# A change to a kernel

A Trainium2 kernel in Tile. Each change is traced through the code before it is run; then its result is given, and at the end why.

## The inputs

From the reference program:

~~~python
D_MODEL = 1024
BATCH = 1
SEQ = 256
DEPTH = 1
D_MIX = D_MODEL
GLA_HEADS = 4
GLA_DV = (D_MIX // 2) // GLA_HEADS
GLA_DK = GLA_DV // 2
GLA_LOWRANK = 16
GLA_TAU = 16.0
GLA_CHUNK = 16
ATT_HEADS = 8
ATT_HD = (D_MIX - GLA_HEADS * GLA_DV) // ATT_HEADS
DILATIONS = ((128, 1), (512, 4), (2048, 16))
ATT_BLOCK = 128
N_GROUPS = 4
EXPERTS_PER_GROUP = 8
N_EXPERTS = N_GROUPS * EXPERTS_PER_GROUP
TOP_K = 2
D_FF_EXPERT = 512
MOE_BLOCK = 128
EPS = 1e-6
GLA_QK = GLA_HEADS * GLA_DK
GLA_V = GLA_HEADS * GLA_DV
ATT_W = ATT_HEADS * ATT_HD
IN_SIZES = (GLA_QK, GLA_QK, GLA_V, GLA_V, GLA_LOWRANK, ATT_W, ATT_W, ATT_W)
IN_SPLITS = tuple(sum(IN_SIZES[:i + 1]) for i in range(len(IN_SIZES) - 1))
IN_COLS = sum(IN_SIZES)
DEPTH_2 = 2
CHUNK = 64
N_MEM = 256
D_MIX_2 = D_MODEL
D_A = D_MIX_2 // 2
D_B = D_MIX_2 - D_A
HGRN_KDIM = 128
HGRN_HEADS = D_A // HGRN_KDIM
HGRN_VDIM = D_A // HGRN_HEADS
POOL_WINDOWS = (2, 4, 8, 16)
POOL_GROUPS = len(POOL_WINDOWS)
XA_HEADS = 4
def setup_inputs(seed=0):
    out = dict(first_inputs(seed))
    for name, value in second_inputs(seed + 1).items():
        if name != "x":
            out[name + "_2"] = value
    return out
def setup_inputs(seed=0):
    import zlib
    import numpy as np
    out = dict(_drawn_inputs(seed))
    spreads = {}
    factors = {'router_group_b': 4.086, 'xa_norm_2': 4.474, 'mem_norm_2': 3.061}
    for name, (base, spread) in spreads.items():
        noise = np.random.default_rng([zlib.crc32(name.encode()), seed]).standard_normal(out[name].shape)
        drawn = base * np.exp(spread * noise) if base else spread * noise
        out[name] = jnp.asarray(drawn.astype(out[name].dtype))
    for name, factor in factors.items():
        out[name] = (out[name] * factor).astype(out[name].dtype)
    return out
~~~

## The kernel

This version passes the check below. Parts that the changes do not touch are left out, as marked.

~~~python
import itertools
from contextlib import ExitStack
import numpy as np
import concourse.bass as bass
import concourse.tile as tile
from concourse import mybir
F32 = mybir.dt.float32
F32R = mybir.dt.float32r
I32 = mybir.dt.int32
U32 = mybir.dt.uint32
AF = mybir.ActivationFunctionType
ALU = mybir.AluOpType
AX = mybir.AxisListType
PSUM = bass.MemoryType.PSUM
EPS = 1e-6
FC = 11
NEG = -1.0e30
def const_arrays():
# ... lines 19 to 22 left out
    for l in range(7):
        hs = 1 << l
        left = np.array([blk * 2 * hs + r for blk in range(64 // hs) for r in range(hs)])
        msk.append(f((a // (2 * hs) == left[None] // (2 * hs)) & (a % (2 * hs) < hs)))
# ... lines 27 to 31 left out
    inv = np.stack([1.0 / np.minimum(t[:16] + 1, w) for w in (2, 4, 8, 16)]).reshape(1, 64)
    io = np.concatenate([np.arange(32), np.arange(4), np.arange(8)]).reshape(1, 44)
    rep = lambda r: np.repeat(r, 128, 0).astype(np.float32)
    return {
# ... lines 36 to 38 left out
        "c_moe": np.concatenate([f(a < b), np.ones((128, 128)), rep(io)], 1).astype(np.float32),
        "c_inv": rep(inv),
    }
def slabs_k(w, cols):
    w = w[:, cols] if cols is not None else w
    k, n = w.shape
    return np.ascontiguousarray(
        w.reshape(k // 512, 4, 128, n // 512, 512).transpose(3, 0, 2, 1, 4)).reshape(-1, 128, 2048)
def slabs_t(w, cols):
    w = w[:, cols] if cols is not None else w
    return np.ascontiguousarray(w.reshape(8, 128, -1, 256).transpose(2, 1, 0, 3)).reshape(-1, 128, 2048)
def pack(inp):
    g = lambda n: np.asarray(inp[n])
    o = dict(const_arrays())
    o["x"] = g("x").reshape(256, 1024)
    w = g("w_in")[0]
    r = np.arange
    o["w_glr"] = np.ascontiguousarray(w[:, 1536:1552].reshape(8, 128, 16).transpose(1, 0, 2))
# ... lines 57 to 62 left out
    o["rows"] = np.stack([
# ... lines 64 to 66 left out
        + [g("final_norm_2")]
        + [np.concatenate([g("hgrn_norm_2")[l]] * 2) for l in range(2)]
        + [np.concatenate([g("gla_norm_g")[0]] * 8)])
    o["w_rt"] = np.ascontiguousarray(np.concatenate(
        [g("router_group_w")[0], g("router_expert_w")[0]], 1).reshape(8, 128, 36).transpose(1, 0, 2))
# ... lines 72 to 78 stand in the diff
    o["s_kv"] = np.stack([slabs_k(kv[l], None) for l in range(2)])
    for l in range(2):
        st = []
        def ffn(n):
            a = np.concatenate([g(n + "_w1_2")[l].reshape(8, 128, 2 * FC, 128),
                                g(n + "_w3_2")[l].reshape(8, 128, 2 * FC, 128)], -1)
            a = a.transpose(2, 1, 0, 3).reshape(FC, 2, 128, 2048)
            b = g(n + "_w2_2")[l].reshape(FC, 2, 128, 1024).transpose(0, 2, 1, 3).reshape(FC, 128, 2048)
# ... lines 87 to 90 left out
        st.append(ffn("ffn1"))
# ... lines 92 to 94 left out
        st.append(slabs_k(g("w_out_2")[l], None))
        st.append(slabs_k(g("xa_wq_2")[l], None))
        st.append(slabs_k(g("xa_wo_2")[l], None))
        st.append(ffn("ffn2"))
        o[f"s_l{l}"] = np.concatenate(st)
    o["lb"] = np.ascontiguousarray(g("lb_logits_2").reshape(2, 4, 128).transpose(2, 0, 1))
    o["pool_w"] = np.ascontiguousarray(g("pool_w_2").transpose(0, 2, 1, 3))
    o["pool_s"] = np.ascontiguousarray(g("pool_scale_2").reshape(2, 4, 128).transpose(0, 2, 1))
    return o
R_N1, R_N2, R_NF = 0, 1, 2
R_L = lambda l, i: 3 + 5 * l + i
R_FIN, R_HL, R_GLA = 13, 14, 16
class Prog:
    def __init__(self, tc, io, ctx):
        self.tc, self.nc, self.io = tc, tc.nc, io
        self.const = ctx.enter_context(tc.tile_pool(name="const", bufs=1))
        self.wp = ctx.enter_context(tc.tile_pool(name="wp", bufs=1))
        self.ap = ctx.enter_context(tc.tile_pool(name="ap", bufs=2))
        self.ps = ctx.enter_context(tc.tile_pool(name="ps", bufs=1, space=PSUM))
        self.dr = ctx.enter_context(tc.tile_pool(name="dr", bufs=1, space=bass.MemoryType.DRAM))
        self.start()
    def mm(self, name="mm"):
        return self.ps.tile([128, 512], F32, name=name, bufs={"mm": 2, "tp": 2, "ac": 4}[name])
    def sb(self, cols, name, bufs=2, dt=F32):
        pool = self.ap if name in ("xn", "ms", "rs") else self.pool
        return pool.tile([128, cols], dt, name=name, bufs=bufs)
    def tmp(self, cols=512):
        return self.ap.tile([128, 576], F32, name="tmp", bufs=self.TMP)[:, :cols]
    def tmp3(self, a, b):
        return self.tmp(a * b).rearrange("p (a b) -> p a b", b=b)
    def bcast_row(self, r, lo=0, hi=1024, name="grow", bufs=1, pool=None):
        t = (pool or self.ap).tile([128, hi - lo], F32, name=name, bufs=bufs)
        self.nc.sync.dma_start(t, self.io["rows"][r:r + 1, lo:hi].to_broadcast([128, hi - lo]))
        return t
    def start(self):
        nc, io, const = self.nc, self.io, self.const
        self.x = []
        for b in range(2):
            xt = const.tile([128, 1024], F32, name=f"x{b}")
            nc.sync.dma_start(xt, io["x"][128 * b:128 * b + 128])
            self.x.append(xt)
        self.id = const.tile([128, 128], F32, name="id")
        nc.sync.dma_start(self.id, io["c_id"])
        self.mhalf = const.tile([128, 8], F32, name="mhalf")
        nc.vector.memset(self.mhalf, -0.5)
        self.msk = const.tile([128, 7, 64], F32, name="msk")
        self.xT = [const.tile([128, 2, 8, 128], F32R, name=f"xT{n}") for n in "hl"]
        self.ms = [None, None]
# ... lines 143 to 145 left out
    RAW, HL, TMP, R2 = 3, 4, 6, 1
    ring = ["raw", "whi", "wlo"] * 3 + ["r2", "whi", "wlo"]
    ri = 0
    M4 = 7
    def slab(self, src):
        nc = self.nc
        raw = self.wp.tile([128, 2048], F32, name="raw", bufs=self.RAW)
        nc.sync.dma_start(raw, src)
        hi = self.wp.tile([128, 2048], F32R, name="whi", bufs=self.HL)
        lo = self.wp.tile([128, 2048], F32R, name="wlo", bufs=self.HL)
        for s in (slice(0, 1024), slice(1024, 2048)):
            nc.scalar.copy(hi[:, s], raw[:, s])
            nc.vector.tensor_sub(lo[:, s], raw[:, s], hi[:, s].bitcast(F32))
        return hi, lo
# ... lines 160 to 165 left out
    def xb(self, b):
        return [t[:, b] for t in self.xT]
    def chunk(self, out, xt, slabs):
        for k in range(8):
            hi, lo = slabs[k // 4]
            s = slice(512 * (k % 4), 512 * (k % 4) + 512)
# ... lines 172 to 199 left out
    def rsqrt(self, r):
        self.nc.gpsimd.tensor_tensor(r, r, self.mhalf[:, :r.shape[1]], op=ALU.pow)
    def square(self, b, n):
        if n == 0:
            self.ms[b] = (self.sb(8, "ms", 4), self.sb(1024, "xn"))
        ms, xn = self.ms[b]
        h = slice(512 * n, 512 * n + 512)
        self.nc.scalar.activation(xn[:, h], self.x[b][:, h], AF.Square, accum_out=ms[:, n:n + 1])
    def add(self, b, n, p, scale=None):
# ... lines 209 to 214 left out
    def norm(self, b, grow, out=None):
        nc = self.nc
        ms, xn = self.ms[b]
        nc.vector.tensor_scalar(ms[:, 2:3], ms[:, 0:1], ms[:, 1:2], 1.0 / 1024, op0=ALU.add, op1=ALU.mult)
        nc.vector.tensor_scalar(ms[:, 3:4], ms[:, 2:3], EPS, None, op0=ALU.add)
        self.rsqrt(ms[:, 3:4])
        xn = xn if out is None else out
        for n in range(2):
            h = slice(512 * n, 512 * n + 512)
            nc.vector.scalar_tensor_tensor(xn[:, h], self.x[b][:, h], ms[:, 3:4], grow[:, h], op0=ALU.mult, op1=ALU.mult)
        return xn
    def transpose4(self, src, n=4):
        tp = self.mm("tp")
        for i in range(n):
            self.nc.tensor.transpose(tp[:, 128 * i:128 * i + 128], src[:, 128 * i:128 * i + 128], self.id)
        return tp[:, :128 * n].rearrange("p (a b) -> p a b", b=128)
    def to_xt(self, b, src, k0):
        self.split(self.transpose4(src), self.xT[0][:, b, k0:k0 + 4, :], self.xT[1][:, b, k0:k0 + 4, :])
    def norm_xt(self, b, grow):
        xn = self.norm(b, grow)
        for g in range(2):
            self.to_xt(b, xn[:, 512 * g:512 * g + 512], 4 * g)
    def scores(self, kt, qt, hd, np_, n):
        nc = self.nc
        res = []
        for e in range(128 // hd):
            s = self.mm("ac")
            for p in range(np_):
                nc.tensor.matmul(s[:, p * n:p * n + n].rearrange("p (a b) -> p a b", b=qt.shape[-1]), kt[hd * e:hd * e + hd, p, :],
                                 qt[hd * e:hd * e + hd, p], start=True, stop=True)
            res.append(s[:, :np_ * n].rearrange("p (a b) -> p a b", b=n))
        return res
    def decay_scores(self, f, kt, qt, hd, np_):
# ... lines 248 to 251 left out
        at = []
        for b in range(2):
            t = self.pool.tile([128, np_, ne, 128], F32, name="at", bufs=2)
            for e, s in enumerate(self.scores(kt[:, b], qt[:, b], hd, np_, 128)):
                nc.vector.tensor_mul(t[:, :, e, :], s, self.id[:, None, :].to_broadcast([128, np_, 128]))
            at.append(t)
# ... lines 258 to 260 left out
        for l in range(7):
            hs, nb = 1 << l, 64 >> l
            for b in range(2):
                for e, s in enumerate(self.scores(kt[:, b], v(qq[:, b], hs, 1), hd, np_, 64)):
# ... lines 265 to 268 left out
            for b in range(2):
                tb = lambda s: w[:, b, :, :, s, None].to_broadcast([128, np_, nb, hs])
                if l < 6 or b == 0:
                    kl = v(kt[:, b], hs, 0)
# ... lines 273 to 281 left out
        for e, s in enumerate(self.scores(kt[:, 0], qq[:, 1], hd, np_, 128)):
            nc.scalar.copy(ax[:, :, e, :], s)
        return [t.rearrange("p a e t -> p (a e) t") for t in at + [ax]]
    def apply_scores(self, at, v, b):
        nc = self.nc
        o = self.mm("ac")
# ... lines 288 to 293 left out
    def head_norm(self, o, gate):
        nc = self.nc
        ms = self.sb(4, "ms4", 4)
        t = self.tmp()
        for h in range(4):
            nc.scalar.activation(t[:, 128 * h:128 * h + 128], o[:, 128 * h:128 * h + 128], AF.Square,
                                 accum_out=ms[:, h:h + 1])
        r = self.sb(4, "r4", 4)
        nc.vector.tensor_scalar(r, ms, 1.0 / 128, EPS, op0=ALU.mult, op1=ALU.add)
        self.rsqrt(r)
        t3, o3 = (a.rearrange("p (a b) -> p a b", b=128) for a in (t, o))
        nc.vector.tensor_mul(t3, o3, r[:, 0:4, None].to_broadcast([128, 4, 128]))
        nc.vector.tensor_mul(t, t, gate)
        return t
    def silu_gate(self, g, grow):
        nc = self.nc
        t = self.sb(512, "gate")
# ... lines 311 to 317 stand in the diff
            for n in range(2):
                self.square(b, n)
            self.norm_xt(b, g1)
        nxt = iter(range(16))
        sl = lambda: [self.slab(io["s_t1"][next(nxt)]) for _ in range(2)]
# ... lines 323 to 334 left out
        grow = self.bcast_row(R_GLA, 0, 512, name="g512", pool=self.pool)
        z = self.mm()
# ... lines 337 to 341 left out
        z2 = self.mm("ac")
        for p in range(2):
            nc.tensor.matmul(z2[:, 256 * p:256 * p + 256], gw[:, 128 * p:128 * p + 128], zt, start=True, stop=True)
        t = self.tmp()
        nc.scalar.activation(t, z2, AF.Abs)
        nc.scalar.activation(t, t, AF.Exp, scale=-1.0)
        nc.scalar.activation(t, t, AF.Ln, bias=1.0)
# ... lines 349 to 354 stand in the diff
        nc.scalar.copy(kt, gk)
        at = self.decay_scores(f, kt, qt, 64, 2)
        aqk = []
        for i in range(2):
            t = self.pool.tile([128, 2, 4, 128], F32, name=f"aT{i}", bufs=1)
            for j, p in enumerate(self.proj_t(sl())):
                nc.scalar.copy(t[:, :, 2 * j:2 * j + 2, :], p)
            aqk.append(t)
        pts = [self.attention_weights(b, aqk, att_c) for b in range(2)]
        w = sl()
        gates = []
        for b in range(2):
# ... lines 367 to 372 stand in the diff
            self.to_xt(b, og, 0)
            self.to_xt(b, self.attention_out(b, pts[b], av), 4)
        self.project_out([sl(), sl()], then)
    def token_major(self, b, w, name):
        p = self.mm()
        self.chunk(p, self.xb(b), w)
        t = self.sb(512, name)
        self.nc.scalar.copy(t, p)
        return t
    def project_out(self, w, then):
        for b in range(2):
            for i in range(2):
                p = self.mm()
                self.chunk(p, self.xb(b), w[i])
                self.add(b, i, p)
            then(b)
    def attention_weights(self, b, aqk, c):
# ... lines 390 to 393 left out
        den = self.sb(8, "rden")
        pts = {}
        for p0 in range(0, 4, 2):
            ss = []
            for e in range(2):
                s = self.mm("ac")
                r = slice(64 * e, 64 * e + 64)
# ... lines 401 to 403 left out
                ss.append(s)
            for e, s in enumerate(ss):
                s3 = s[:, :2 * nk].rearrange("p (a b) -> p a b", b=nk)
                pr = self.tmp()
                pr3 = pr[:, :2 * nk].rearrange("p (a b) -> p a b", b=nk)
                nc.vector.tensor_add(pr3, s3, bias[:, None, :].to_broadcast([128, 2, nk]))
                mx = self.sb(4, "mx", 4)
                nc.vector.tensor_reduce(mx[:, 0:2], pr3, axis=AX.X, op=ALU.max)
                nc.vector.tensor_scalar(mx[:, 2:4], mx[:, 0:2], -0.125, None, op0=ALU.mult)
                for p in range(2):
                    h = 2 * (p0 + p) + e
# ... lines 415 to 422 stand in the diff
    def attention_out(self, b, pts, av):
        nc = self.nc
        pts, den = pts
        po = self.mm("ac")
# ... lines 427 to 433 left out
        o = self.tmp()
# ... lines 435 to 437 left out
    def ffn(self, slabs, then):
        nc = self.nc
        acc = [[self.mm("ac") for _ in range(2)] for _ in range(2)]
        def down(c, b, h, w):
            (hh, hl), (hi, lo) = h, w
            for k in range(2):
                for n in range(2):
                    q = slice(1024 * k + 512 * n, 1024 * k + 512 * n + 512)
# ... lines 446 to 448 left out
        for c in range(FC):
            hh, hl = (self.pool.tile([128, 2, 2, 128], F32R, name=n, bufs=2) for n in ("fhh", "fhl"))
            hs[c] = hh, hl
            if c < 2:
                w = [self.slab(next(slabs)) for _ in range(2)]
# ... lines 454 to 456 left out
                for b, c_ in ((0, 0), (0, 1), (1, 0), (1, 1)):
                    h = self.mm()
                    xh, xl = self.xb(b)
                    for m in range(2):
                        hi, lo = ws[-1 - c_][m]
                        for k in range(8):
                            s = slice(256 * k, 256 * k + 256)
                            self.mm3(h[:, 256 * m:256 * m + 256], (xh, xl), k, hi[:, s], lo[:, s], k == 0, k == 7)
                    sl = self.tmp(256)
# ... lines 466 to 470 left out
                ws[0] = self.slab(next(slabs))
                for b in range(2):
                    down(0, b, hs[0], ws[0])
            else:
                for m in range(2):
                    hi, lo = self.slab(next(slabs))
                    h = self.mm()
                    for s in range(2):
                        for k in range(8):
                            q = slice(256 * k + 128 * s, 256 * k + 128 * s + 128)
                            self.mm3t(h[:, 256 * s:256 * s + 256], k, hi[:, q], lo[:, q], k == 0, k == 7)
                    sl = self.tmp(256)
# ... lines 483 to 486 left out
                ws[c - 1] = self.slab(next(slabs))
# ... lines 488 to 490 left out
        ws[FC - 1] = self.slab(next(slabs))
        for b in range(2):
            for c in (FC - 2, FC - 1):
                down(c, b, hs[c], ws[c])
            for n in range(2):
                self.add(b, n, acc[b][n], 0.5)
            then(b)
    def mixer2(self, l, slabs, then):
        nc, io = self.nc, self.io
        sl = lambda: [self.slab(next(slabs)) for _ in range(2)]
        hg = self.bcast_row(R_HL + l, 0, 512, name="g512", pool=self.pool)
# ... lines 502 to 507 left out
        f, kt, qt = self.m4(4, 128), self.m4(4, 128), self.m4(4, 128)
        for j, p in enumerate(self.proj_t(sl())):
            h = slice(2 * j, 2 * j + 2)
            nc.scalar.activation(f[:, :, h, :], p, AF.Sigmoid)
            nc.scalar.activation(kt[:, :, h, :], p, AF.Sigmoid, scale=-1.0)
            if l:
                for m in range(2 * j, 2 * j + 2):
                    om, lb = (self.lb[:, i, m:m + 1] for i in range(2))
# ... lines 516 to 519 left out
        at = self.decay_scores(f, kt, qt, 128, 4)
# ... lines 521 to 523 left out
        for b in range(2):
            p = self.mm()
            self.chunk(p, self.xb(b), w)
            gates.append(self.silu_gate(p, hg))
# ... lines 528 to 530 left out
        for b in range(2):
# ... lines 532 to 536 left out
            for i in range(2):
                nc.scalar.copy(u[:, 2 * i:2 * i + 2, 16:144], ut[i][:, b])
            us.append(u)
            pp = self.tmp().rearrange("p (a b) -> p a b", b=128)
            prev, lo = u, 0
            for g in range(4):
# ... lines 543 to 546 left out
                nc.vector.scalar_tensor_tensor(pp[:, g], sm[:, g, 16:], 1.0 / (2 * d), u[:, g, 16:],
                                               op0=ALU.mult, op1=ALU.subtract)
# ... lines 549 to 552 left out
            y = self.mm("ac")
# ... lines 554 to 557 left out
            yt.append(ys)
        for b in range(2):
            self.split(yt[b], self.xT[0][:, b, 4:8, :], self.xT[1][:, b, 4:8, :])
            self.to_xt(b, self.head_norm(self.apply_scores(at, v, b), gates[b]), 0)
        self.project_out([sl(), sl()], then)
    def xattn(self, l, slabs, then):
        nc = self.nc
        sl = lambda: [self.slab(next(slabs)) for _ in range(2)]
        kts, vms = [], []
        for i in range(2):
            for src, dst in ((self.kv[l][0][:, 4 * i:4 * i + 4, :], kts), (self.kv[l][1][:, :, 512 * i:512 * i + 512], vms)):
# ... lines 569 to 571 left out
                dst.append(t)
        w = [sl(), sl()]
        for b in range(2):
            qt = self.pool.tile([128, 1024], F32, name="m4", bufs=self.M4).rearrange("p (a b) -> p a b", b=128)
            for i in range(2):
                p = self.mm()
                self.chunk(p, self.xb(b), w[i])
                s = self.tmp()
                nc.scalar.mul(s, p, 0.0625)
                nc.scalar.copy(qt[:, 4 * i:4 * i + 4, :], self.transpose4(s))
            for i in range(2):
                kt, vm = kts[i], vms[i]
                s = self.mm("ac")
                for h in range(2):
                    for d in range(2):
                        nc.tensor.matmul(s[:, 256 * h:256 * h + 256], qt[:, 4 * i + 2 * h + d, :],
                                         kt[:, 2 * h + d, :], start=d == 0, stop=d == 1)
                mx = self.sb(8, "mx", 4)
                s3 = s.rearrange("p (a b) -> p a b", b=256)
                nc.vector.tensor_reduce(mx[:, 0:2], s3, axis=AX.X, op=ALU.max, negate=True)
                pr = self.tmp()
                pr3 = pr.rearrange("p (a b) -> p a b", b=256)
                for h in range(2):
                    nc.scalar.activation(pr3[:, h], s3[:, h], AF.Exp, bias=mx[:, h:h + 1], accum_out=mx[:, 2 + h:3 + h])
                nc.vector.reciprocal(mx[:, 4:6], mx[:, 2:4])
                for h in range(2):
                    nc.vector.tensor_scalar(pr3[:, h], pr3[:, h], mx[:, 4 + h:5 + h], None, op0=ALU.mult)
                pt = self.tmp3(4, 128)
                nc.scalar.copy(pt, self.transpose4(pr))
                o = self.mm("ac")
                for h in range(2):
                    for d in range(2):
                        for j in range(2):
                            q = 256 * h + 128 * d
                            nc.tensor.matmul(o[:, 128 * (2 * h + d):128 * (2 * h + d) + 128], vm[:, j, q:q + 128],
                                             pt[:, 2 * h + j, :], start=j == 0, stop=j == 1)
                self.split(o.rearrange("p (a b) -> p a b", b=128), self.xT[0][:, b, 4 * i:4 * i + 4, :], self.xT[1][:, b, 4 * i:4 * i + 4, :])
        self.project_out([sl(), sl()], then)
    def raw_slab(self, src):
        q = self.ring[self.ri % len(self.ring)]
        self.ri += 1
        if q == "r2":
            raw = self.pool.tile([128, 2048], F32, name="r2", bufs=self.R2)
        else:
# ... lines 616 to 628 stand in the diff
            j = self.sb(1024, "xn")
            ms = self.sb(8, "ms", 4)
            nc.scalar.activation(j, m, AF.Square, accum_out=ms[:, 0:1])
            nc.vector.tensor_scalar(ms[:, 1:2], ms[:, 0:1], 1.0 / 1024, EPS, op0=ALU.mult, op1=ALU.add)
            self.rsqrt(ms[:, 1:2])
# ... lines 634 to 641 stand in the diff
                    for k in range(8):
                        ws = w[k // 4][:, 512 * (k % 4):512 * (k % 4) + 512]
                        if c < 2:
                            nc.tensor.matmul(p[:, 128 * m:128 * m + 128], ws[:, 128 * m:128 * m + 128], mt[:, b, k, :],
                                             start=k == 0, stop=k == 7)
                        else:
                            nc.tensor.matmul(p, mt[:, b, k, :], ws, start=k == 0, stop=k == 7)
                t = self.tmp()
                nc.scalar.copy(t, p)
                if c < 2:
                    nc.gpsimd.dma_start(kt[:, 4 * c:4 * c + 4, 128 * b:128 * b + 128], t.rearrange("p (a b) -> p a b", b=128))
                else:
                    nc.gpsimd.dma_start(vm[:, b, 512 * (c - 2):512 * (c - 2) + 512], t)
            yield
    def first_of(self, v, iota, n, name):
        nc = self.nc
        mx, lo = self.sb(1, "mx1", 8), self.sb(1, "lo1", 8)
        oh = self.sb(n, name, 4)
        nc.vector.tensor_reduce(mx, v, axis=AX.X, op=ALU.max)
        nc.vector.tensor_scalar(oh, v, mx, None, op0=ALU.is_equal)
        nc.vector.scalar_tensor_tensor(oh, oh, -64.0, iota, op0=ALU.mult, op1=ALU.add)
# ... lines 663 to 665 left out
    def route(self, lg, cm):
        nc, pool = self.nc, self.pool
        mg, gh = self.first_of(lg[:, 0:4], cm[:, 288:292], 4, "gh")
        c = self.sb(8, "rt", 4)
        nc.vector.tensor_scalar(c[:, 0:1], mg, -1.0, None, op0=ALU.mult)
        ex = self.sb(4, "rx", 4)
        nc.scalar.activation(ex, lg[:, 0:4], AF.Exp, bias=c[:, 0:1], accum_out=c[:, 1:2])
        t = self.sb(32, "r32", 4).rearrange("p (g e) -> p g e", e=8)
        ghb = gh[:, :, None].to_broadcast([128, 4, 8])
        nc.vector.tensor_mul(t, lg[:, 4:36].rearrange("p (g e) -> p g e", e=8), ghb)
        es = self.sb(8, "es", 4)
        nc.vector.tensor_reduce(es, t.rearrange("p g e -> p e g"), axis=AX.X, op=ALU.add)
        v1, o1 = self.first_of(es, cm[:, 292:300], 8, "oh8")
        nc.vector.scalar_tensor_tensor(es, o1, -3.0e38, es, op0=ALU.mult, op1=ALU.add)
# ... lines 680 to 682 left out
        nc.vector.scalar_tensor_tensor(c[:, 4:5], c[:, 3:4], 1.0, c[:, 1:2], op0=ALU.add, op1=ALU.mult)
# ... lines 684 to 687 left out
        m8 = self.sb(8, "es", 4)
        nc.vector.tensor_add(m8, o1, o2)
        nc.vector.tensor_mul(as_, m8[:, None, :].to_broadcast([128, 4, 8]), ghb)
        g8 = self.sb(8, "es", 4)
        nc.vector.tensor_scalar(g8, o1, c[:, 5:6], None, op0=ALU.mult)
# ... lines 693 to 699 stand in the diff
        nc.sync.dma_start(cm, io["c_moe"])
        lt, ones, iota = cm[:, 0:128], cm[:, 128:256], cm[:, 256:288]
        wr = pool.tile([128, 8, 36], F32, name="wr")
        nc.sync.dma_start(wr, io["w_rt"])
        br = pool.tile([128, 36], F32, name="br")
# ... lines 705 to 708 left out
        slot = pool.tile([128, 32], F32, name="slot")
        nc.vector.tensor_scalar(slot, iota, -1.0e4, None, op0=ALU.add)
        xs, gts, ass = [], [], []
        for b in range(2):
            xn = self.norm(b, g2)
            for q in range(2):
                self.to_xt(b, xn[:, 512 * q:512 * q + 512], 4 * q)
            lg = self.mm()
            for k in range(8):
                self.mm3(lg[:, 0:36], self.xb(b), k, wrh[:, k, :], wrl[:, k, :], k == 0, k == 7)
            ls = self.sb(36, "lg")
            nc.vector.tensor_add(ls, lg[:, 0:36], br)
            gt, as_ = self.route(ls, cm)
            xs.append([pool.tile([128, 1024], F32R, name=f"x{s}n", bufs=2) for s in "hl"])
            self.split(xn, *xs[b])
            gts.append(gt.rearrange("p g e -> p (g e)"))
            ass.append(as_.rearrange("p g e -> p (g e)"))
        keys = []
        rk = self.mm("tp")
        for b in range(2):
            terms = [(ones, ass[0]), (lt, ass[1])] if b else [(lt, ass[0])]
            for i, (m, a) in enumerate(terms):
                nc.tensor.matmul(rk[:, 32 * b:32 * b + 32], m, a, start=i == 0, stop=i == len(terms) - 1)
        for b in range(2):
            nc.tensor.matmul(rk[:, 64:96], ones, ass[b], start=b == 0, stop=b == 1)
        for b in range(2):
            key = pool.tile([128, 32], F32, name="key", bufs=2)
            nc.vector.scalar_tensor_tensor(key, ass[b], -1.0e4, rk[:, 32 * b:32 * b + 32], op0=ALU.mult, op1=ALU.add)
            keys.append(key)
        cmax = pool.tile([128, 1], F32, name="cmax")
# ... lines 739 to 755 stand in the diff
            t = pool.tile([128, 4, 32], F32R, name="d", bufs=4)
            u = pool.tile([128, 4, 32], F32, name="dg", bufs=2)
            sh = [128, 4, 32]
            nc.vector.tensor_tensor(t, slot[:, None, :].to_broadcast(sh),
                                    keys[b][:, 4 * g:4 * g + 4, None].to_broadcast(sh), op=ALU.is_equal)
            nc.vector.tensor_mul(u, t.bitcast(F32), gts[b][:, 4 * g:4 * g + 4, None].to_broadcast(sh))
            d.append(t.rearrange("p e r -> p (e r)"))
            dg.append(u.rearrange("p e r -> p (e r)"))
        xg = pool.tile([128, 8, 128], F32, name="xg", bufs=2)
        for q in range(2):
            p = self.mm("ac")
            for k in range(4):
                f = slice(128 * (4 * q + k), 128 * (4 * q + k) + 128)
                for i, (b, s) in enumerate(((0, 0), (0, 1), (1, 0), (1, 1))):
                    nc.tensor.matmul(p[:, 128 * k:128 * k + 128], xs[b][s][:, f], d[b], start=i == 0, stop=i == 3)
            nc.scalar.copy(xg[:, 4 * q:4 * q + 4, :], p.rearrange("p (a b) -> p a b", b=128))
        p = self.mm("tp")
        for b in range(2):
            nc.tensor.transpose(p[:, 128 * b:128 * b + 128], d[b].bitcast(F32), self.id)
        for b in range(2):
            nc.tensor.matmul(p[:, 256:257], dg[b], ones[:, 0:1], start=b == 0, stop=b == 1)
        dt = pool.tile([128, 256], F32R, name="dt", bufs=2)
# ... lines 778 to 855 stand in the diff
            nc.vector.tensor_sub(t[:, i, :], t[:, i, :], a)
            nc.scalar.activation(t[:, i, :], t[:, i, :], AF.Exp)
        nc.vector.tensor_add(c, t[:, 0, :], t[:, 1, :])
        nc.vector.reciprocal(c, c)
        for i in range(2):
            nc.vector.tensor_mul(t[:, i, :], t[:, i, :], c)
        nc.vector.tensor_add(a, t[:, 0, :], t[:, 1, :])
        nc.vector.tensor_sub(r[:, 1, :], a, t[:, 0, :])
        nc.vector.tensor_scalar(r[:, 0, :], r[:, 1, :], -1.0, 1.0, op0=ALU.mult, op1=ALU.add)
# ... lines 865 to 878 stand in the diff
            if upto == 1:
                return
            self.mixer2(l, sl, stop if upto == 2 else self.then_norm(R_L(l, 2)))
            if upto == 2:
                return
            self.xattn(l, sl, stop if upto == 3 else self.then_norm(R_L(l, 3)))
            if upto == 3:
                return
            if l < layers[-1]:
                then = self.then_norm(R_L(l + 1, 0))
            elif last is None:
                then = stop
            else:
                then = self.then_out(last)
            self.ffn(sl, then)
    def then_out(self, row):
        g = self.bcast_row(row)
        def then(b):
            out = self.norm(b, g)
            self.nc.sync.dma_start(self.io["o"][128 * b:128 * b + 128], out)
        return then
def program(tc, stage=9, **io):
    with ExitStack() as ctx:
        p = Prog(tc, io, ctx)
        p.kv = {}
        stop = lambda b: None
        def phase(name):
            st = ExitStack()
            p.pool = st.enter_context(tc.tile_pool(name=name, bufs=1, reuse_waits="tile"))
            return st
        def squares(b):
            for n in range(2):
                p.square(b, n)
        def store():
# ... lines 913 to 951 stand in the diff
    import concourse.bacc as bacc
    from concourse.bass_utils import run_bass_kernel_spmd
    nc = bacc.Bacc("TRN2", target_bir_lowering=False, num_devices=1)
    arrays = {n: np.ascontiguousarray(a) for n, a in pack(inputs).items()}
    io = {n: nc.dram_tensor(n, a.shape, mybir.dt.from_np(a.dtype), kind="ExternalInput").ap()
          for n, a in arrays.items()}
    io["o"] = nc.dram_tensor("o", (256, 1024), F32, kind="ExternalOutput").ap()
# ... lines 959 to 961 left out
    return r.results[0]["o"].reshape(1, 256, 1024)
~~~

## The check

Each version is built for the chip and then run in the instruction-level simulator with its race detector on. The run must end, and the outputs must be finite and agree with the reference within bounds. A version can fail by a data race, a semaphore race, a deadlock, NaN or inf, wrong values, a read of memory that it has not written, or a refusal by the build. The simulator fills memory that was never written with NaN and refuses most reads of bytes that still belong to an earlier tile. Tile gives a tile its slot at its first write; tiles of one tag take their slots in the order in which the code first writes them, while other ready work may be reordered; a deadlock over slots is found when the kernel is built.

## Change 1, to the kernel above

~~~diff
--- before.py
+++ after.py
@@ -72,7 +72,7 @@
     o["b_rt"] = np.concatenate([g("router_group_b")[0], g("router_expert_b")[0]]).reshape(1, 36)
     up = np.stack([g("expert_w1")[0], g("expert_w3")[0]])
     up = up.reshape(2, 8, 4, 8, 128, 512).transpose(1, 3, 0, 4, 2, 5).reshape(8, 16, 128, 2048)
-    dn = g("expert_w2")[0].reshape(8, 4, 4, 128, 2, 512).transpose(0, 2, 4, 3, 1, 5).reshape(8, 8, 128, 2048)
+    dn = g("expert_w2")[0].reshape(8, 4, 4, 128, 2, 512).transpose(0, 4, 2, 3, 1, 5).reshape(8, 8, 128, 2048)
     o["s_moe"] = np.concatenate([up, dn], 1)
     o["mem"] = g("mem_2").reshape(256, 1024)
     kv = g("xa_wkv_2")
@@ -311,7 +311,7 @@
         nc.scalar.activation(t, g, AF.Silu)
         nc.vector.tensor_mul(t, t, grow)
         return t
-    def mixer1(self, then):
+    def mixer1(self, then, mem=False):
         nc, io = self.nc, self.io
         g1 = self.bcast_row(R_N1)
         for b in range(2):
@@ -349,6 +349,7 @@
         nc.vector.scalar_tensor_tensor(t, z2, 0.0, t, op0=ALU.min, op1=ALU.subtract)
         f = self.m4(2, 128)
         nc.scalar.activation(f, t.rearrange("p (m b t) -> p b m t", m=2, b=2), AF.Exp, scale=1.0 / 16)
+        self.lower_bound()
         gq, gk = self.proj_t(sl())
         qt, kt = self.m4(2, 128), self.m4(2, 128)
         nc.scalar.mul(qt, gq, 0.125)
@@ -367,6 +368,8 @@
             p = self.mm()
             self.chunk(p, self.xb(b), w)
             gates.append(self.silu_gate(p, grow))
+        if mem:
+            self.memory_norm(0)
         av = tok(sl(), "v1")
         for b in range(2):
             og = self.head_norm(self.apply_scores(at, gv, b), gates[b])
@@ -415,8 +418,8 @@
                     nc.scalar.activation(pr3[:, p], pr3[:, p], AF.Exp, scale=0.125, bias=mx[:, 2 + p:3 + p])
                     nc.vector.scalar_tensor_tensor(pr3[:, p], pr3[:, p], 1.0, cnt, op0=ALU.mult, op1=ALU.mult,
                                                    accum_out=den[:, h:h + 1])
-                pt = self.pool.tile([128, 4, 128], F32, name="pt", bufs=8)
-                nc.scalar.copy(pt[:, :2 * (b + 1)], self.transpose4(pr, 2 * (b + 1)))
+                pt = self.pool.tile([128, 2 * (b + 1), 128], F32, name=f"pt{b}", bufs=4)
+                nc.scalar.copy(pt, self.transpose4(pr, 2 * (b + 1)))
                 pts[p0, e] = pt
         nc.vector.reciprocal(den, den)
         return pts, den
@@ -616,13 +619,10 @@
             raw = self.wp.tile([128, 2048], F32, name=q, bufs=self.RAW if q == "raw" else self.HL)
         self.nc.sync.dma_start(raw, src)
         return raw
-    def memory_kv(self, l):
+    def memory_norm(self, l):
         nc, io = self.nc, self.io
-        kt = self.dr.tile([128, 8, 256], F32, name=f"kT{l}")
-        vm = self.dr.tile([128, 2, 1024], F32, name=f"vm{l}")
-        self.kv[l] = kt, vm
         grow = self.bcast_row(R_L(l, 4))
-        mt = self.pool.tile([128, 2, 8, 128], F32, name="mT", bufs=1)
+        self.mt = mt = self.mp.tile([128, 2, 8, 128], F32, name="mT", bufs=1)
         for b in range(2):
             m = self.sb(1024, "xn")
             nc.sync.dma_start(m, io["mem"][128 * b:128 * b + 128])
@@ -634,8 +634,17 @@
             nc.vector.scalar_tensor_tensor(j, m, ms[:, 1:2], grow, op0=ALU.mult, op1=ALU.mult)
             for g in range(2):
                 nc.scalar.copy(mt[:, b, 4 * g:4 * g + 4, :], self.transpose4(j[:, 512 * g:512 * g + 512]))
+    def memory_kv(self, l, normed=False):
+        nc, io = self.nc, self.io
+        kt = self.dr.tile([128, 8, 256], F32, name=f"kT{l}")
+        vm = self.dr.tile([128, 2, 1024], F32, name=f"vm{l}")
+        self.kv[l] = kt, vm
         for c in range(4):
             w = [self.raw_slab(io["s_kv"][l, 2 * c + i]) for i in range(2)]
+            yield
+            if c == 0 and not normed:
+                self.memory_norm(l)
+            mt = self.mt
             for b in range(2):
                 p = self.mm("ac")
                 for m in range(4) if c < 2 else range(1):
@@ -693,7 +702,7 @@
         nc.vector.scalar_tensor_tensor(g8, o2, c[:, 6:7], g8, op0=ALU.mult, op1=ALU.add)
         nc.vector.tensor_mul(gt, g8[:, None, :].to_broadcast([128, 4, 8]), ghb)
         return gt, as_
-    def moe(self, fill=None):
+    def moe(self, then, fill=None):
         nc, io, tc, pool = self.nc, self.io, self.tc, self.pool
         g2 = self.bcast_row(R_N2)
         cm = pool.tile([128, 300], F32, name="cm")
@@ -739,17 +748,67 @@
         nc.vector.tensor_reduce(cmax, rk[:, 64:96], axis=AX.X, op=ALU.max)
         imax = pool.tile([128, 1], I32, name="imax")
         nc.vector.tensor_copy(imax, cmax)
-        for _ in range(2):
-            if fill is not None:
-                next(fill, None)
+        fill = fill or iter(())
+        ahead = []
+        def slabs():
+            for g in range(8):
+                for i in range(24):
+                    yield g, i
+        order = slabs()
+        def load(n):
+            for g, i in itertools.islice(order, n):
+                ahead.append(self.raw_slab(io["s_moe"][g, i]))
+        def slab():
+            if not ahead:
+                load(1)
+            return ahead.pop(0)
+        part = lambda g: self.gather(g, slot, ones, xs, keys, gts)
+        next(fill, None)
+        rows = part(0)
         for g in range(8):
-            self.experts(g, slot, ones, xs, keys, gts)
-            if fill is not None:
-                next(fill, None)
-        n = nc.values_load(imax[0:1, 0:1], min_val=0, max_val=256)
-        with tc.If(n > 32):
-            self.overflow(keys, gts)
-    def experts(self, g, slot, ones, xs, keys, gts):
+            self.experts(rows, slab, then if g == 7 else self.add_to, lambda: [next(fill, None) for _ in range(2)])
+            if g < 7:
+                rows = part(g + 1)
+            if g == 2:
+                load(12)
+                n = nc.values_load(imax[0:1, 0:1], min_val=0, max_val=256)
+                with tc.If(n > 32):
+                    self.overflow(keys, gts)
+    def add_to(self, b, n, p):
+        s = self.x[b][:, 512 * n:512 * n + 512]
+        self.nc.vector.tensor_add(s, p, s)
+    def then_norms(self, rows, follow):
+        nc = self.nc
+        g = []
+        def then(b, n, p):
+            if not g:
+                g.extend((self.bcast_row(rows[0], name="gf", pool=self.pool), self.bcast_row(rows[1])))
+            gf, gn = g
+            self.add_to(b, n, p)
+            if n == 0:
+                self.ms[b] = (self.sb(8, "ms", 4), self.sb(1024, "xn"))
+            ms, v = self.ms[b]
+            h = slice(512 * n, 512 * n + 512)
+            nc.scalar.activation(self.tmp(), self.x[b][:, h], AF.Square, accum_out=ms[:, n:n + 1])
+            nc.vector.tensor_mul(v[:, h], self.x[b][:, h], gf[:, h])
+            nc.scalar.activation(self.tmp(), v[:, h], AF.Square, accum_out=ms[:, 2 + n:3 + n])
+            if n == 0:
+                return
+            nc.vector.tensor_scalar(ms[:, 4:5], ms[:, 0:1], ms[:, 1:2], 1.0 / 1024, op0=ALU.add, op1=ALU.mult)
+            nc.vector.tensor_scalar(ms[:, 5:6], ms[:, 2:3], ms[:, 3:4], 1.0 / 1024, op0=ALU.add, op1=ALU.mult)
+            nc.vector.tensor_scalar(ms[:, 4:5], ms[:, 4:5], EPS, None, op0=ALU.add)
+            nc.vector.scalar_tensor_tensor(ms[:, 5:6], ms[:, 4:5], EPS, ms[:, 5:6], op0=ALU.mult, op1=ALU.add)
+            self.rsqrt(ms[:, 4:6])
+            nc.scalar.mul(self.x[b], v, ms[:, 4:5])
+            follow(b, v, ms[:, 5:6], gn)
+        return then
+    def scaled_xt(self, b, v, r, g):
+        for q in range(2):
+            h = slice(512 * q, 512 * q + 512)
+            t = self.tmp()
+            self.nc.vector.scalar_tensor_tensor(t, v[:, h], r, g[:, h], op0=ALU.mult, op1=ALU.mult)
+            self.to_xt(b, t, 4 * q)
+    def gather(self, g, slot, ones, xs, keys, gts):
         nc, io, pool = self.nc, self.io, self.pool
         d, dg = [], []
         for b in range(2):
@@ -778,78 +837,77 @@
         nc.scalar.copy(dt, p[:, 0:256])
         sg = self.sb(1, "sg", 4)
         nc.vector.tensor_copy(sg, p[:, 256:257])
+        return xg, dt, sg
+    def experts(self, rows, slab, then, fill):
+        nc, pool = self.nc, self.pool
+        xg, dt, sg = rows
         h = [self.mm() for _ in range(2)]
         for k in range(8):
             for s in range(2):
-                w = self.raw_slab(io["s_moe"][g, 2 * k + s])
+                w = slab()
                 for j in range(4):
                     nc.tensor.matmul(h[s][32 * j:32 * j + 32], xg[:, k, 32 * j:32 * j + 32],
                                      w[:, 512 * j:512 * j + 512], start=k == 0, stop=k == 7)
+        fill()
         hs = self.tmp()
         nc.scalar.activation(hs, h[0], AF.Silu)
         nc.vector.tensor_mul(hs, hs, h[1])
         ht = self.tmp3(4, 128)
         nc.scalar.copy(ht, self.transpose4(hs))
-        y = [self.mm("ac") for _ in range(2)]
-        for k in range(4):
-            for n in range(2):
-                w = self.raw_slab(io["s_moe"][g, 16 + 2 * k + n])
+        for n in range(2):
+            y = self.mm("ac")
+            for k in range(4):
+                w = slab()
                 for j in range(4):
-                    nc.tensor.matmul(y[n][32 * j:32 * j + 32], ht[:, k, 32 * j:32 * j + 32],
+                    nc.tensor.matmul(y[32 * j:32 * j + 32], ht[:, k, 32 * j:32 * j + 32],
                                      w[:, 512 * j:512 * j + 512], start=k == 0, stop=k == 3)
-        for n in range(2):
             yh = pool.tile([128, 512], F32R, name="yh", bufs=2)
             yl = pool.tile([128, 512], F32R, name="yl", bufs=2)
-            nc.scalar.mul(yh, y[n], sg)
-            nc.vector.scalar_tensor_tensor(yl, y[n], sg, yh.bitcast(F32), op0=ALU.mult, op1=ALU.subtract)
+            nc.scalar.mul(yh, y, sg)
+            nc.vector.scalar_tensor_tensor(yl, y, sg, yh.bitcast(F32), op0=ALU.mult, op1=ALU.subtract)
             for b in range(2):
                 p = self.mm("ac")
                 for i, part in enumerate((yh, yl)):
                     nc.tensor.matmul(p, dt[:, 128 * b:128 * b + 128], part, start=i == 0, stop=i == 1)
-                s = self.x[b][:, 512 * n:512 * n + 512]
-                nc.vector.tensor_add(s, p, s)
+                then(b, n, p)
     def overflow(self, keys, gts):
         nc, io, tc, pool = self.nc, self.io, self.tc, self.pool
-        go, xf = [], []
+        go = []
         for b in range(2):
             t = pool.tile([128, 32], F32, name="go", bufs=2)
-            u = pool.tile([128, 32], F32, name="go2", bufs=2)
             nc.vector.tensor_scalar(t, keys[b], 32.0 - 1.0e4, None, op0=ALU.is_ge)
             nc.vector.tensor_mul(t, t, gts[b])
             go.append(t)
-            f = self.wp.tile([128, 2048], F32, name="whi", bufs=self.HL)[:, :1024].rearrange("p (a b) -> p a b", b=128)
-            nc.vector.tensor_add(f, self.xT[0][:, b].bitcast(F32), self.xT[1][:, b].bitcast(F32))
-            xf.append(f)
+        def load(g, i, c):
+            w = self.tmp()
+            nc.sync.dma_start(w, io["s_moe"][bass.ds(g, 1), i, :, c].rearrange("o p c -> p (o c)"))
+            return w
         with tc.For_i(0, 8, 1) as g:
             for j in range(4):
                 c = slice(512 * j, 512 * j + 512)
-                hts = []
                 for b in range(2):
                     h = [self.mm() for _ in range(2)]
                     for k in range(8):
                         for s in range(2):
-                            w = self.wp.tile([128, 2048], F32, name="raw", bufs=self.RAW)
-                            nc.sync.dma_start(w[:, 0:512], io["s_moe"][bass.ds(g, 1), 2 * k + s, :, c].rearrange("o p c -> p (o c)"))
-                            nc.tensor.matmul(h[s], xf[b][:, k, :], w[:, 0:512], start=k == 0, stop=k == 7)
+                            w = load(g, 2 * k + s, c)
+                            for i in range(2):
+                                nc.tensor.matmul(h[s], self.xT[i][:, b, k, :].bitcast(F32), w, start=k + i == 0, stop=k + i == 8)
                     hs = self.tmp()
                     nc.scalar.activation(hs, h[0], AF.Silu)
                     nc.vector.tensor_mul(hs, hs, h[1])
                     ht = self.tmp3(4, 128)
                     nc.scalar.copy(ht, self.transpose4(hs))
-                    y = [self.mm("ac") for _ in range(2)]
-                    for k in range(4):
-                        for n in range(2):
-                            w = self.wp.tile([128, 2048], F32, name="raw", bufs=self.RAW)
-                            nc.sync.dma_start(w[:, 0:512], io["s_moe"][bass.ds(g, 1), 16 + 2 * k + n, :, c].rearrange("o p c -> p (o c)"))
-                            nc.tensor.matmul(y[n], ht[:, k, :], w[:, 0:512], start=k == 0, stop=k == 3)
                     for n in range(2):
+                        y = self.mm("ac")
+                        for k in range(4):
+                            nc.tensor.matmul(y, ht[:, k, :], load(g, 16 + 4 * n + k, c), start=k == 0, stop=k == 3)
                         s = self.x[b][:, 512 * n:512 * n + 512]
-                        nc.vector.scalar_tensor_tensor(s, y[n], go[b][:, bass.ds(4 * g + j, 1)], s, op0=ALU.mult, op1=ALU.add)
+                        nc.vector.scalar_tensor_tensor(s, y, go[b][:, bass.ds(4 * g + j, 1)], s, op0=ALU.mult, op1=ALU.add)
     def lower_bound(self):
         nc = self.nc
-        t = self.pool.tile([128, 4, 4], F32, name="lbt")
+        t = self.const.tile([128, 4, 4], F32, name="lbt")
         nc.sync.dma_start(t[:, 0:2, :], self.io["lb"])
-        self.lb = r = self.pool.tile([128, 2, 4], F32, name="lb")
+        self.lb = r = self.const.tile([128, 2, 4], F32, name="lb")
         a, c = t[:, 2, :], t[:, 3, :]
         nc.vector.tensor_tensor(a, t[:, 0, :], t[:, 1, :], op=ALU.max)
         for i in range(2):
@@ -865,14 +923,11 @@
     def then_norm(self, row):
         g = self.bcast_row(row)
         return lambda b: self.norm_xt(b, g)
-    def second(self, first, layers=(0, 1), upto=9, last=R_FIN):
+    def second(self, layers=(0, 1), upto=9, last=R_FIN):
         nc, io = self.nc, self.io
         self.inv = self.pool.tile([128, 4, 16], F32, name="inv")
         nc.sync.dma_start(self.inv.rearrange("p a b -> p (a b)"), io["c_inv"])
-        self.lower_bound()
         stop = lambda b: None
-        for b in range(2):
-            first(b)
         for l in layers:
             sl = iter([io[f"s_l{l}"][i] for i in range(88)])
             self.ffn(sl, stop if upto == 1 else self.then_norm(R_L(l, 1)))
@@ -913,39 +968,40 @@
             for b in range(2):
                 tc.nc.sync.dma_start(io["o"][128 * b:128 * b + 128], p.x[b])
         if stage in (1, 9):
+            mem = ExitStack()
+            p.mp = mem.enter_context(tc.tile_pool(name="mp", bufs=1, reuse_waits="tile"))
             with phase("p1"):
-                p.mixer1(stop)
+                p.mixer1(stop, stage == 9)
         if stage == 2:
             for b in range(2):
                 squares(b)
         if stage in (2, 9):
             with phase("p2"):
-                kv = None
+                fill = None
                 if stage == 9:
-                    kv = itertools.chain(p.memory_kv(0), p.memory_kv(1))
-                p.moe(kv)
-        if stage in (2, 9):
-            g = p.bcast_row(R_NF)
-            for b in range(2):
-                squares(b)
-                p.norm(b, g, p.x[b])
+                    fill = itertools.chain(p.memory_kv(0, True), p.memory_kv(1))
+                p.moe(p.then_norms((R_NF, R_L(0, 0)), p.scaled_xt if stage == 9 else lambda *a: None), fill)
+        if stage in (1, 9):
+            mem.close()
         if stage == 9 or stage >= 10:
             l, upto = divmod(stage - 10, 4) if stage >= 10 else (0, 9)
             if stage >= 10:
                 p.load_masks()
+                p.lower_bound()
                 if upto != 1:
                     with phase("p2"):
+                        p.mp = p.pool
                         for _ in p.memory_kv(l):
                             pass
             with phase("p3"):
-                nrm = p.then_norm(R_L(l, 0))
-                def first(b):
-                    squares(b)
-                    nrm(b)
                 if stage == 9:
-                    p.second(first)
+                    p.second()
                 else:
-                    p.second(first, (l,), upto or 4, None)
+                    nrm = p.then_norm(R_L(l, 0))
+                    for b in range(2):
+                        squares(b)
+                        nrm(b)
+                    p.second((l,), upto or 4, None)
         if stage != 9:
             store()
 def kernel(**inputs):
~~~

### Trace

1. Hunks in order.
 - `dn` transpose: the order of the 8 down slabs per group.
 - `mixer1(then, mem)`: calls `lower_bound()` and, if `mem`, `memory_norm(0)`. Tags `grow`, `xn`, `ms`, PSUM `tp`, pool `mp`.
 - `pt` becomes `pt0`/`pt1`, 4 slots each.
 - `memory_kv` splits: the norm moves out and a `yield` is added between load and use.
 - `moe`: slab iterator, `ahead`, gather one group early, overflow after group 2.
 - `add_to`, `then_norms`, `scaled_xt`: final norm and first norm of part two, fused into group 7. New tag `gf`.
 - `experts`: n outer, k inner, one `y` bank at a time.
 - `overflow`: weights in `tmp`, hi and lo of xT instead of their sum.
 - `lower_bound` moves to `const`; `second` loses `first`; `program` opens and closes `mp`.

2. Down slabs. Axes are g, j, k, p, n, c. The old order (0,2,4,3,1,5) gives index 2k+n; the new (0,4,2,3,1,5) gives 4n+k. `experts` pops 16 slabs as 2k+s (`for k`, `for s`), then 8 with n outer: i = 16, 17, 18, 19 for n=0 and 20..23 for n=1. `overflow` reads `16 + 4 * n + k`. All three agree.

3. Does the generator finish? Each c of `memory_kv` yields after the load and after the use: 8 per layer, 16 in all. `moe` takes 1 before group 0 and 2 per group, 17 in all. Call 1 loads c0; group 0 computes c0 and loads c1; group 3 computes c3 of layer 0 and loads c0 of layer 1; group 4 runs `memory_norm(1)` and computes. Group 7 computes the last c, and call 17 meets the default `None`. Both kT and vm are complete before `second`.

4. `self.mt`. Layer 0 is written in `mixer1` under `mem=True`, which stage 9 passes. It lives in `mp`, opened before p1 and closed after p2, so nesting is last in, first out. Layer 1 takes the single `mT` slot in group 4, after the last layer-0 reader in group 3. `mt = self.mt` comes after the norm. No stale read.

5. Row buffers. `grow` has one slot. `g1` is finished before `memory_norm(0)`; `g2` is last read in the routing norm; `memory_norm(1)` takes it in group 4; `then_norms` in group 7. `gf` has its own tag. Uses never nest, so nothing waits on itself. `xn` has 2 slots: `m` and `j` fill them in the norm, and group 7 holds one per b with no other `xn` allocated between n=0 and n=1.

6. Can kv slabs starve the ring? The ring has 12 entries and the slots are raw 3, whi 4, wlo 4, r2 1, also 12. A kv pair is loaded, then 8 down slabs and 16 up slabs pass before its use in code order. Suppose the pair holds the r2 slot: a later up slab needs r2, and its matmul precedes the kv use in code. The kv matmuls need only `mt`, `w` and an `ac` bank; earlier `ac` tiles are y, p and the gather's, none of which needs the later up slabs. The kv copies take `tmp` before that group's `hs`. So the kv matmuls are ready work that can go ahead and free the slots. No cycle.

7. The place with less freedom is group 2. Its fill computes c2 and loads c3's pair; 8 down slabs follow, then `part(3)`, then `load(12)`, then `tc.If`. The pair plus 12 new slabs is 14 tiles for 12 slots, and the pair's readers come in group 3's fill, after the `If`. Must all 12 loads be issued before the `If`? The body of `overflow` reads xT, keys, gts and x and takes slots only from `tmp`, `mm`, `tp`, `ac` and `go`; it names no `wp` or r2 tile. Nothing in it depends on the last two loads. The block is scheduled as a unit, which forbids mixing its inside with the outside but does not itself make outside loads precede it. The two loads can then follow the `If`, after the kv matmuls. If the builder treated the `If` as a fence in code order, this would be a slot deadlock; no printed line establishes such a fence. This stays the main risk.

8. Overflow arithmetic. `start=k + i == 0` holds only at k=0, i=0; `stop=k + i == 8` only at k=7, i=1. h[0] and h[1] are different banks, so each opening clears only its own bits. Both operands are read as F32, and hi·w + lo·w equals the former sum's product. xT still holds the routing input, because `scaled_xt` writes it only in group 7. Updating x after group 2 is safe: additions commute and the norm comes last. `tmp` has 6 slots; during down slabs only `ht` stays live beside the loads.

9. Expert PSUM. `y[32*j:32*j+32]` uses four quadrants of one bank. The Trainium skill's PSUM page says a first matmul clears bits over the bank and only the quadrants written, so four groups may interleave over k. With `y` and two `p` there are three `ac` tiles per n, within 4 slots.

10. Fused norm. Columns 0,1 hold the sums of x² and 2,3 the sums of (x·gf)²; `ms[:, 4:5]` becomes a+EPS and `ms[:, 5:6]` becomes q + EPS·(a+EPS). The old second norm is v·(a+EPS)^-½ scaled by (q/(a+EPS)+EPS)^-½, which equals v·(q+EPS(a+EPS))^-½. These match. Calls come as (b0,n0), (b1,n0), (b0,n1), (b1,n1), so every column is written before it is read. `rsqrt` is on GpSimd with SBUF operands only; `add_to` reads PSUM on Vector with one PSUM input, which is legal. `nc.scalar.mul(self.x[b], v, ...)` reads both halves of v after the second call.

11. `pt0` is [128,2,128] and `pt1` [128,4,128]; the transposes fill 2(b+1) blocks exactly, and four tiles per b match 4 slots. Reads in lines 427-433 are left out; the earlier version wrote no further blocks either. `self.lb` is made in `mixer1` and kept in `const`, so `mixer2` finds it; stages from 10 make it themselves.

12. Space. p2 in bytes: const 27008, wp 90112, ap 26240 make 143360. The p2 pool is about 57400 with `gf` 4096 and r2 8192, and mT adds 8192: near 209000, plus rounding of small tiles, against about 212,800. It fits narrowly, with the unseen `rs` tag not counted. p1 gains 8192 for mT and loses 4096 through `pt`; its total cannot be formed, since `m4` and `att_c` are left out.

13. Weighing. Layouts, norms, generator counts and buffers all close. The riskiest new access is `load(12)` before `tc.If(n > 32)` with a kv pair outstanding; it is closed by `w = self.tmp()` in `overflow`, which keeps the block off the ring, provided waiting loads may pass the block. Space in p1 is second. A pass is expected, with a slot deadlock as the likeliest alternative.

Verdict before the run: it passes the check (chance of passing: 63 in 100).

### Result

The version passed the check.

## Why change 1 passed

A near version deadlocked:

~~~text
DeadlockException: Deadlock detected!
Tile grow_1376 (needed by I-1377, InstDMACopy from kernel.py::127) is waiting for a slot of tag 'grow' (without tag= or offset=, a tile's tag is its name) of pool 'ap' (bufs=1); all of that tag's slots are held by grow_1374.
Tile raw_1720 (needed by I-1721, InstDMACopy from kernel.py::620) is waiting for a slot of tag 'raw' (without tag= or offset=, a tile's tag is its name) of pool 'wp' (bufs=3); all of that tag's slots are held by raw_1600, raw_1666, raw_1684.
[cut]
~~~

From that version to this one:

~~~diff
--- before.py
+++ after.py
@@ -780,6 +780,9 @@
     def then_norms(self, rows, follow):
         nc = self.nc
-        gf, gn = self.bcast_row(rows[0], name="gf", pool=self.pool), self.bcast_row(rows[1])
+        g = []
         def then(b, n, p):
+            if not g:
+                g.extend((self.bcast_row(rows[0], name="gf", pool=self.pool), self.bcast_row(rows[1])))
+            gf, gn = g
             self.add_to(b, n, p)
             if n == 0:
~~~

The one-slot tag `grow` is where it could most easily have broken. Three rows use it in program order around `moe`: `g2`, the row that `memory_norm(1)` fetches during the fill, and `rows[1]` of `then_norms`. The passing version fetches the last one inside `then`, under `if not g:`, which first runs in group 7. By then `g2` and the row of `memory_norm(1)` have had all their readers.

In the near version `then_norms` called `self.bcast_row(rows[1])` in its own body. That body runs while the arguments of `p.moe(p.then_norms(...), fill)` are evaluated, so before `g2 = self.bcast_row(R_N2)`. The row took the only slot and was read last in group 7, while `g2` waited behind it. The routing norm needs `g2`, the gathers need the routing, and group 7 needs them: a cycle.

The message says `grow_1376` waits and `grow_1374` holds every `grow` slot. Likely these are `g2` and `rows[1]`; the message does not name the rows. `raw_1720` waits on three held `raw` slots. In the ring's order these fit one slab of `memory_kv` and two expert slabs, whose matmuls all come after the first gather in code order.

The deciding rule, that a tag's slots are given at first write in code order, comes from the stated check; the message adds only the tag, its one slot and the tile that holds it.

On a chip. No chip run of this version is shown, and a pass in the simulator leaves that open.

The trace in hindsight. The forecast was right. Step 5 decided it: `then_norms` takes `grow` "in group 7", after `g2` and `memory_norm(1)`. It did not quote `if not g:`, the line that makes this so, and step 13 ranked other risks higher.

Step 7's list of the slots that `overflow` takes agrees with its printed body, which names no `wp` or r2 tile. Step 3's 16 yields and 17 calls recount correctly.

The build settles step 7's doubt about `load(12)` before `tc.If` and step 12's doubt about space. Step 7 rested on a guess about how the `If` orders outside loads; steps 11 and 12 rested partly on left-out lines.

To carry over. When a helper that returns a callback fetches a tile of a one-slot tag, check when its body runs against the other users of that tag: a fetch at argument evaluation can hold the slot until a last reader that depends on a tile still waiting for it.
